# A change to a kernel

A Trainium2 kernel in Tile. Each change is traced through the code before it is run; then its result is given, and at the end why.

## The inputs

From the reference program:

~~~python
D_MODEL = 1024
BATCH = 1
SEQ = 2048
DEPTH = 1
DEC_BATCH = 8
DEC_SEQ = 16
PAST_LEN = 512
CHUNK = 64
HEAD_DIM = 64
N_FOX = 6
N_RWKV = 6
N_MEM = 4
W_FOX = N_FOX * HEAD_DIM
W_RWKV = N_RWKV * HEAD_DIM
W_MEM = N_MEM * HEAD_DIM
D_MIX = W_FOX + W_RWKV + W_MEM
N_MEM_TOK = 256
LORA_W = 32
LORA_A = 32
Q_BLOCK = 128
NORM_EPS = 1e-6
GN_EPS = 64e-5
FOX_COLS = 4 * W_FOX + N_FOX
RWKV_COLS = 4 * W_RWKV + LORA_W + LORA_A
MEM_COLS = 2 * W_MEM
N_IN = FOX_COLS + RWKV_COLS + MEM_COLS
kernel_name = "fox_rwkv7_memxattn_streaming_step"
_drawn_inputs = setup_inputs
def setup_inputs(seed: int = 0) -> dict:
    key = jax.random.key(seed)
    ks = iter(jax.random.split(key, 48))
    def nrm(shape, s=1.0):
        return s * jax.random.normal(next(ks), shape, jnp.float32)
    def gain(shape):
        return 1.0 + 0.05 * nrm(shape)
    return {
        "x_prompt": nrm((BATCH, SEQ, D_MODEL)),
        "x_sample": nrm((DEC_BATCH, DEC_SEQ, D_MODEL)),
        "mem_prompt": nrm((BATCH, N_MEM_TOK, D_MODEL)),
        "cache_fox_k": nrm((DEPTH, DEC_BATCH, PAST_LEN, N_FOX, HEAD_DIM)),
        "cache_fox_v": nrm((DEPTH, DEC_BATCH, PAST_LEN, N_FOX, HEAD_DIM)),
        "cache_fox_logf": jax.nn.log_sigmoid(2.0 + nrm((DEPTH, DEC_BATCH, PAST_LEN, N_FOX))),
        "cache_mem_k": nrm((DEPTH, DEC_BATCH, N_MEM_TOK, N_MEM, HEAD_DIM)),
        "cache_mem_v": nrm((DEPTH, DEC_BATCH, N_MEM_TOK, N_MEM, HEAD_DIM)),
        "state_rwkv": nrm((DEPTH, DEC_BATCH, N_RWKV, HEAD_DIM, HEAD_DIM), 0.3),
        "state_rwkv_shift": nrm((DEPTH, DEC_BATCH, 1, RWKV_COLS)),
        "norm_g": gain((DEPTH, D_MODEL)),
        "w_in": nrm((DEPTH, D_MODEL, N_IN), D_MODEL ** -0.5),
        "fox_q_g": gain((DEPTH, HEAD_DIM)),
        "fox_k_g": gain((DEPTH, HEAD_DIM)),
        "fox_b_f": 2.0 + 0.1 * nrm((DEPTH, N_FOX)),
        "rwkv_mu": jax.random.uniform(next(ks), (DEPTH, RWKV_COLS), jnp.float32, 0.1, 0.9),
        "rwkv_w0": -0.5 + 0.5 * nrm((DEPTH, W_RWKV)),
        "rwkv_w_up": nrm((DEPTH, LORA_W, W_RWKV), 0.3 * LORA_W ** -0.5),
        "rwkv_a0": 0.1 * nrm((DEPTH, W_RWKV)),
        "rwkv_a_up": nrm((DEPTH, LORA_A, W_RWKV), 0.5 * LORA_A ** -0.5),
        "rwkv_k_k": 0.85 + 0.05 * nrm((DEPTH, W_RWKV)),
        "rwkv_k_a": gain((DEPTH, W_RWKV)),
        "rwkv_r_k": 0.1 * nrm((DEPTH, W_RWKV)),
        "rwkv_gn_w": gain((DEPTH, W_RWKV)),
        "rwkv_gn_b": 0.01 * nrm((DEPTH, W_RWKV)),
        "mem_norm_g": gain((DEPTH, D_MODEL)),
        "w_mem_kv": nrm((DEPTH, D_MODEL, 2 * W_MEM), D_MODEL ** -0.5),
        "mem_q_g": gain((DEPTH, HEAD_DIM)),
        "mem_k_g": gain((DEPTH, HEAD_DIM)),
        "w_out": nrm((DEPTH, D_MIX, D_MODEL), D_MIX ** -0.5),
    }
def setup_inputs(seed=0):
    import zlib
    import numpy as np
    out = dict(_drawn_inputs(seed))
    spreads = {}
    factors = {'cache_fox_logf': 3.513,
     'fox_q_g': 21.475,
     'rwkv_k_k': 89.248,
     'rwkv_gn_w': 4.286,
     'rwkv_gn_b': 34.599,
     'mem_q_g': 21.369}
    for name, (base, spread) in spreads.items():
        noise = np.random.default_rng([zlib.crc32(name.encode()), seed]).standard_normal(out[name].shape)
        drawn = base * np.exp(spread * noise) if base else spread * noise
        out[name] = __import__('jax').numpy.asarray(drawn.astype(out[name].dtype))
    for name, factor in factors.items():
        out[name] = (out[name] * factor).astype(out[name].dtype)
    return out
~~~

## The kernel

This version passes the check below. Parts that the changes do not touch are left out, as marked.

~~~python
import collections
import math
from contextlib import ExitStack
import concourse.bass as bass
import concourse.tile as tile
from concourse import mybir
from concourse._compat import with_exitstack
F32 = mybir.dt.float32
F32R = mybir.dt.float32r
BF16 = mybir.dt.bfloat16
AF = mybir.ActivationFunctionType
ALU = mybir.AluOpType
# ... lines 13 to 22 left out
PMB, PSB, PB, ZB, GRP, LAG, NKB, BIG, POB, PTB = 2, 2, 14, 2, 4, 1, 4, 8, 1, 3
# ... lines 24 to 45 left out
def kernel_body(ctx: ExitStack, tc: tile.TileContext, I: dict, O: dict):
    nc = tc.nc
    V, S, G, PE, SY = nc.vector, nc.scalar, nc.gpsimd, nc.tensor, nc.sync
    VG = G if VGP else V
    def mm(out, lhsT, rhs, start=True, stop=True):
        PE.matmul(out, lhsT, rhs, start=start, stop=stop, skip_group_check=True)
    def tt(e, out, a, b, op):
        e.tensor_tensor(out=out, in0=a, in1=b, op=op)
    def stt(out, a, s, b, op0, op1):
        V.scalar_tensor_tensor(out=out, in0=a, scalar=s, in1=b, op0=op0, op1=op1)
    def ts(e, out, a, s1, s2, op0, op1):
        e.tensor_scalar(out=out, in0=a, scalar1=s1, scalar2=s2, op0=op0, op1=op1)
    def bc(ap, shape):
        while len(ap.shape) < len(shape):
            ap = ap.unsqueeze(len(ap.shape))
        return ap.to_broadcast(shape)
    M, A_, SUB, MAX = ALU.mult, ALU.add, ALU.subtract, ALU.max
# ... lines 63 to 77 left out
    ident = ct("ident", [128, 128])
    SY.dma_start(ident, I["ident"])
# ... lines 80 to 100 left out
    with ExitStack() as p1:
        c1 = pools(p1, "c1")
        rv = pools(p1, "rv")
# ... lines 104 to 117 left out
        vh = c1t("vh", [128, 24])
        HW0, HA0, NKK, HKK, HKA, OHKA, GW5, GB5 = 0, 3, 6, 9, 12, 15, 18, 21
        for dst, src, s1, s2 in ((HW0, V_W0, 0.5, 0.0), (HA0, V_A0, 0.5, 0.0), (NKK, V_KK, -1.0, 0.0),
                                 (HKK, V_KK, 0.5, 0.0), (HKA, V_KA, 0.5, 0.0), (OHKA, V_KA, -0.5, 1.0),
                                 (GW5, V_GNW, 0.5, 0.0), (GB5, V_GNB, 0.5, 0.0)):
            ts(V, vh[:, dst:dst + 3], vec[:, src:src + 3], s1, s2, M, A_)
# ... lines 124 to 134 left out
        WX = [c1t(f"WX_{j}", [128, 8 * 65], F32, ce) for j in range(1)]
        XT = [c1t(f"XT_{j}", [128, 8, 64], F32, ce) for j in range(2)]
        for j in range(2):
            G.memset(XT[j], 0.0)
        AD = c1t("AD", [128, 8, 128])
        G.memset(AD, 0.0)
        inv_d = [dt(f"inv{j}_d", [16, 4160]) for j in range(2)]
        for x in inv_d:
            SY.dma_start(x.rearrange("a b -> (a b)").rearrange("(p c) -> p c", c=1024), AD[0:65].rearrange("p c t -> p (c t)"))
        first16 = c1t("first16", [128, 1])
        pj = pools(p1, "pj", bufs=3, space=bass.MemoryType.PSUM)
        pg = pools(p1, "pg", bufs=2, space=bass.MemoryType.PSUM)
# ... lines 147 to 189 left out
        def prep_x(tok0, n, xtok, xT, gcol, tiles=None, between=lambda: None):
# ... lines 191 to 197 left out
            for t0, t1 in ((0, 2), (2, 5)) if first else ((0, nt),):
                c0, c1 = 128 * t0, 128 * t1
                if first:
                    m = c1 - c0
                    sqs = [rv.tile([128, 8, 256], F32, tag="gm", name="xsq", bufs=2)] if not t0 else [
                        rv.tile([128, 5, 384], F32, tag="gm", name="xsq", bufs=2), rv.tile([128, 3, 384], F32, tag="su", name="xsq2")]
                    pq = ps.tile([128, 512], F32, tag="ra", name="pq")
                    if not t0:
                        threes = [ws.tile([128, 2, 4, 256], F32, tag="hl", name="xraw").rearrange("p x a b -> p (x a b)")[
                            :, 0:1920].rearrange("p (k c) -> p k c", k=3) for _ in range(2)]
                        threes += [rv.tile([128, 1, 640], F32, tag=t_, name="xraw") for t_ in ("bk", "bt")]
# ... lines 209 to 231 left out
                for t in range(t0, t1):
                    mm(pb[:, 128 * t - c0:128 * t - c0 + 128], rsq[:, t:t + 1].to_broadcast([128, 128]), ident)
# ... lines 234 to 236 left out
                for k in range(KC):
# ... lines 238 to 243 left out
                    for r_, o, a, b in cuts:
                        stt(raw[:, a:b], raw[:, a:b], vec[:, gcol + k:gcol + k + 1], r_[:, a - o:b - o], M, M)
# ... lines 246 to 250 left out
        def shifted(source, m, ci, blocks, it, key):
            xs = (rv if key in "gv" else rw).tile([128, 513], F32, tag="xsk" if key == "l" else "xs" + key, name="xs" + key,
# ... lines 253 to 256 left out
            for off, n in blocks:
# ... lines 258 to 260 left out
                stt(xs[:m, off:off + npr], out[:m, :npr], om, xs[:m, off:off + npr], M, A_)
                if it == 3:
                    S.copy(sho[:m, ci, 8:9], out[:m, npr - 1:npr])
                if off + n > 512:
                    sp = out[:m, npr:n].rearrange("p (s t) -> p s t", t=16)
                    S.copy(sho[:m, ci, 0:8], sp[:, :, 15])
                    xss = (rv if key in "gv" else rw).tile([128, 128], F32, tag="xssk" if key == "l" else "xss" + key, name="xss" + key, bufs=3)
                    x3 = xss[:m, :].rearrange("p (s t) -> p s t", t=16)
                    S.activation(x3[:, :, 1:16], sp[:, :, 0:15], AF.Identity, scale=mu)
                    G.tensor_copy(x3[:, :, 0], shp[:m, ci, :])
                    stt(x3, sp, om, x3, M, A_)
            if it < 3:
                G.tensor_copy(carry[:m, ci:ci + 1], xs[:m, 512:513])
            return xs[:m, 0:512], xss
        def lora_in(sb, blocks, it):
            def turned_(off, n):
                pt = pj.tile([128, 512], F32, tag="pj", name="plo")
                for t in range(n // 128):
                    PE.transpose(pt[0:64, 128 * t:128 * t + 128], sb[:, off // 128 + t, :], ident)
                return pt
            xs, xss = shifted(turned_, 64, 12, blocks, it, "l")
            for src, off, n in ((xs, 0, 512), (xss, 512, 128)):
                if src is None:
                    continue
                for j in range(2):
                    tmp = rw.tile([32, 512], F32, tag=("e1", "e3")[j], name="ltmp")[:, :n]
                    S.activation(tmp, src[32 * j:32 * j + 32, :n], AF.Identity if j else AF.Tanh)
                    hi = LW[0:32, j, off:off + n]
                    V.tensor_copy(hi, tmp)
                    V.tensor_copy(LW[64:96, j, off:off + n], hi.bitcast(F32))
                    tt(V, LW[32:64, j, off:off + n], tmp, hi.bitcast(F32), SUB)
        state = {"n": 0}
        quarters = [(0, 0), (1, 1), (0, 1), (1, 0)]
        def at(h, a=0):
            return slice(64 * (h ^ a), 64 * (h ^ a) + 64)
        def per_head(sq, nt):
            pss = ps.tile([128, 512], F32, tag="ra", name="pss")
            for t in range(nt):
                for j in range(2):
                    mm(pss[64 * j:64 * j + 64, t:t + nt + 1:nt], sq[:, 128 * t + 64 * j:128 * t + 64 * j + 64],
                       bones[:, 0:128:64].bitcast(F32))
            r = sm.tile([128, 8], F32, tag="inv", name="inv")[:, :2 * nt]
            V.tensor_copy(r, pss[:, :2 * nt])
            return r
        def spread(out, r, nt):
            n = 2 * nt
            pt = ps.tile([128, 512], F32, tag="ra", name="spt")
            PE.transpose(pt[0:n, 0:128], r, ident)
            rr = sm.tile([8, 128], F32, tag="spr", name="spr", bufs=1)[:n]
            S.copy(rr, pt[0:n, 0:128])
            sp_d = dt("sp_d", [8, 128], bufs=4)
            SY.dma_start(sp_d[:n], rr)
            for h in range(2):
                SY.dma_start(out[at(h)], sp_d[nt * h:nt * h + nt].rearrange("t p -> (t p)").partition_broadcast(64))
        def rwkv_in(p, k, r, v, g, sample, tok0):
            n, seg, nseg, nch = (128, 16, 8, 2) if sample else (512, 64, 8, 8)
            j = state["n"] % 2
            state["n"] += 1
            ar, xtb, nt = AR0[j], XT[j], n // 128
            lo_ = 512 if sample else 0
            seg3 = lambda ap: ap.rearrange("p (s t) -> p s t", t=seg)
            ch3 = lambda ap: ap.rearrange("p (c t) -> p c t", t=64)
            col = lambda base: vh[:, base + p:base + p + 1]
            t_ = {}
            for nm in ("e1", "e2", "e3", "e5"):
                t_[nm] = rw.tile([128, 512], F32, tag=nm, name=nm)[:, :n]
            e1, e2, e3, e5 = (t_[x] for x in ("e1", "e2", "e3", "e5"))
            iw = e2
            S.activation(ar[:, 1, :n], k, AF.Square, scale=vec[:, V_KK + p:V_KK + p + 1])
            inv = per_head(ar[:, 1, :n], nt)
            V.tensor_scalar_max(inv, inv, 1e-24)
            V.reciprocal(inv, inv)
            zw = ps.tile([128, 512], F32, tag="ra", name="zw")
            mm(zw[:, :n], WUP[:, 0, 128 * p:128 * (p + 1)], LW[:, 0, lo_:lo_ + n])
            S.activation(e1, zw[:, :n], AF.Tanh, bias=col(HW0), scale=0.5)
            za = ps.tile([128, 512], F32, tag="ra", name="za")
            mm(za[:, :n], WUP[:, 1, 128 * p:128 * (p + 1)], LW[:, 1, lo_:lo_ + n])
            S.activation(e3, za[:, :n], AF.Tanh, bias=col(HA0), scale=0.5)
            S.activation(e5, g, AF.Tanh, scale=0.5)
            gt = g
            stt(gt, e5, 1.0, g, A_, M)
            ts(V, e1, e1, 0.5, 0.5, M, A_)
            V.tensor_tensor_scan(e2, reset[:, 512:640] if sample else reset[:, 0:512], e1, 0.0, M, A_)
            wx = WX[0][:, :nseg * (seg + 1)].rearrange("p (s t) -> p s t", t=seg + 1)
            V.memset(wx[:, :, 0:1], 1.0)
            S.activation(wx[:, :, 1:seg + 1], seg3(e2), AF.Exp, scale=-C0)
# ... lines 347 to 371 stand in the diff
            pbn = ps.tile([128, 512], F32, tag="ra", name="pbn")
            eh = rw.tile([128, 512], F32R, tag="e2", name="eh")[:, :n]
            el = rw.tile([128, 512], F32R, tag="e3", name="el")[:, :n]
            S.copy(eh, e1)
            tt(G, el, e1, eh.bitcast(F32), SUB)
            mm(pbn[:, :n], bones, eh, stop=False)
            mm(pbn[:, :n], bones, el, start=False)
            bv = rv.tile([128, 512], F32, tag="bv", name="bv", bufs=2)[:, :n]
# ... lines 380 to 391 stand in the diff
            for t in range(1, 15):
                w = tmp[:nl, :t * (15 - t)].rearrange("p (a b) -> p a b", b=15 - t)
                tt(V, w, bc(yt[:, 0:t, t:t + 1], [nl, t, 15 - t]),
                   yt[:, t:t + 1, t + 1:].to_broadcast([nl, t, 15 - t]), M)
                tt(V, yt[:, 0:t, t + 1:], yt[:, 0:t, t + 1:], w, A_)
            V.memset(yt.rearrange("p a b -> p (a b)")[:, 0:256:17], 1.0)
            SY.dma_start(diagonal(inv_d[j]), yt)
            for h in range(2):
                for q in (0, 32):
                    SY.dma_start(xd[64 * h + q:64 * h + q + 32, :nch], rows_of(inv_d[j], h)[q:q + 32, :, q:q + 32])
            return p, sample, n, nch, tok0, ar, xtb, xd, gm, wc, gt, bv, bk, v
        def rwkv_mid(p, sample, n, nch, tok0, ar, xtb, xd, gm, wc, gt, bv, bk, v):
            ch3 = lambda ap: ap.rearrange("p (c t) -> p c t", t=64)
            if sample:
                for h in range(2):
                    V.memset(xtb[64 * h:64 * h + 32, :nch, 32:64], 0.0)
            else:
# ... lines 409 to 419 stand in the diff
                        qq = slice(32 * q, 32 * q + 32)
                        mm(gp[qq, 8 + c, :], g1[qq, c, :], xd[qq, c, :])
                stt(xd[:, :, 16:32], gp[:, 8:16, 16:32], first16, xd[:, :, 16:32], M, A_)
                V.transpose(xt_, xd)
# ... lines 424 to 430 stand in the diff
                    for a in (0, 64):
                        mm(gp[a:a + 32, 8 + c, :], g1[a + 32:a + 64, c, :], xd[a + 32:a + 64, c, :])
                for a in (0, 64):
                    S.copy(xtb[a:a + 32, :, 32:64], gp[a:a + 32, 8:16, :])
            for q in range(4):
                qq = slice(32 * q, 32 * q + 32)
                S.copy(xtb[qq, :nch, 32 * (q % 2):32 * (q % 2) + 32], xd[qq, :nch, :])
            if sample:
                for h in range(2):
                    V.tensor_copy(gm[at(h), h, :nch, 0:64], ch3(ar[at(h), 0, :n]))
            for a in range(2):
                if sample:
                    for c in range(nch):
                        z = bk[:, c, a, :].rearrange("p (s t) -> p s t", t=16)
                        tt(G, z, z, bc(wc[:, 4 * c:4 * c + 4], [128, 4, 16]), M)
                else:
                    tt(G, bk[:, :, a, :], bk[:, :, a, :], bc(wc, [128, 8, 64]), M)
            bt = rv.tile([128, 2, 8, 64], F32, tag="bt", name="bt")
            two = rv.tile([128, 2, 1024], F32, tag="su", name="su")
            if sample:
                sS, um_so = (two[:, j].rearrange("p (c h s v) -> p c h s v", c=2, h=2, s=4) for j in range(2))
                uv = rv.tile([128, 2, 2, 64], F32, tag="x1", name="sU")
                for h in range(2):
                    for c in range(2):
                        SY.dma_start(sS[64 * h:64 * h + 64, c, h, :, :],
                                     I["stateT"][4 * c:4 * c + 4, 2 * p + h].rearrange("s k v -> k s v"))
            else:
# ... lines 458 to 488 stand in the diff
        def rwkv_scan(p, sample, n, nch, tok0, ar, xtb, gm, bt, wc, gt, bv, su):
            ch3 = lambda ap: ap.rearrange("p (c t) -> p c t", t=64)
            if sample:
                sS, uv, um_so = su
                um, so = um_so[:, 0], um_so[:, 1]
                py = ps.tile([128, 8, 64], F32, tag="sc", bufs=2, name="sy")
                m4 = seqm.unsqueeze(2).to_broadcast([128, 4, 64])
                for c in range(nch):
                    sc = ps.tile([128, 8, 64], F32, tag="sc", bufs=2, name="sc")
                    pp_, pS = (sc[:, a:a + 4, :].rearrange("p a b -> p (a b)") for a in (0, 4))
                    for h in range(2):
                        mm(pp_[at(h)], gm[:, h, c, 0:64], sS[:, c, h])
                    pb = sm.tile([128, 64], F32, tag="pb", name="pb_")
                    w = sm.tile([128, 4, 64], F32, tag="w4", name="w4", bufs=1)
                    tt(V, w, pp_.rearrange("p (s v) -> p s v", v=64), m4, M)
                    V.tensor_reduce(out=pb, in_=w.rearrange("p s v -> p v s"), op=A_, axis=AX.X)
                    pu = sc[:, 0, :]
                    for h in range(2):
                        mm(pu[at(h)], xtb[at(h), c, :], pb[at(h)])
                    for h in range(2):
                        (V.tensor_copy if h else S.copy)(uv[at(h), h, c, :], pu[at(h)])
                    for h in range(2):
                        tt(V, um[:, h], uv[:, h, c, :].unsqueeze(1).to_broadcast([128, 4, 64]), m4, M)
                    for h in range(2):
                        mm(pS[at(h)], bt[:, h, c, :], um[:, h])
                    for h in range(2):
                        rr = at(h)
                        w = sm.tile([128, 4, 64], F32, tag="w4", name="w4b", bufs=1)
                        tt(V, w[rr], sS[rr, c, h, :, :], bc(wc[rr, 4 * c:4 * c + 4], [64, 4, 64]), M)
                        tt(V, so[rr, c], w[rr], pS[rr].rearrange("p (s v) -> p s v", v=64), A_)
                    for h in range(2):
                        mm(py[at(h), c, :], uv[:, h, c, :], gm[:, h, c, 64:128])
                    for h in range(2):
                        for s in range(4):
                            mm(py[at(h), c, 16 * s:16 * s + 16], sS[at(h), c, h, s, :],
                               ar[at(h), 1, 64 * c + 16 * s:64 * c + 16 * s + 16], start=False)
                return p, sample, n, nch, tok0, gt, bv, py, so
            uv, zr = su
            za = rv.tile([128, 8, 64], F32, tag="za", name="za")
            for c0 in range(0, 8, 4):
                pz = pg.tile([128, 4, 2, 64], F32, tag="gr", bufs=2, name="pz")
                for c in range(4):
                    for h in range(2):
# ... lines 532 to 544 stand in the diff
                    for h in range(2):
                        S.copy(AD[at(h), :, at(h)], pz[at(h)])
            pS = ps.tile([128, 8, 64], F32, tag="sc", bufs=2, name="sc")
            for c in range(8):
                for h in range(2):
                    mm(pS[at(h), c, :], bt[:, h, c, :], uv[:, h, c, :], start=c == 0)
            py = ps.tile([128, 8, 64], F32, tag="sc", bufs=2, name="sy")
            for c in range(8):
                for h in range(2):
                    mm(py[at(h), c, :], uv[:, h, c, :], gm[:, h, c, 64:128], start=c == 0)
            st = rv.tile([128, 8, 64], F32, tag="st", name="st")
            cur, states = ST[:, p, :], []
            for c in range(8):
                states.append(cur)
                mm(pS[:, c, :], AD[:, c, :], cur, start=False)
                dst = st[:, c, :]
                stt(dst, cur, wc[:, c:c + 1], pS[:, c, :], M, A_)
                cur = dst
            for c in range(8):
                for h in range(2):
                    mm(py[at(h), c, :], states[c][at(h)], ya[at(h), c, :], start=False)
            G.tensor_copy(ST[:, p, :], cur)
            return p, sample, n, nch, tok0, gt, bv, py, None
        def rwkv_out(p, sample, n, nch, tok0, gt, bv, py, so):
            nt = n // 128
            two = rv.tile([128, 2, 512], F32, tag="bt", name="yd")
            ysb, sq = two[:, 0, :n], two[:, 1, :n]
            S.copy(ysb, py.rearrange("p c t -> p (c t)")[:, :n])
            yc = pg.tile([128, 512], F32, tag="gr", bufs=2, name="yc")[:, :n]
            mm(yc, centre, ysb)
            S.activation(sq, yc, AF.Square)
            S.copy(ysb, yc)
            r = per_head(sq, nt)
            rsqrt_small(r, r, 2 * nt, 1.0 / 64, GN_EPS)
            spread(sq, r, nt)
            stt(ysb, ysb, vh[:, GW5 + p:GW5 + p + 1], sq, M, M)
            stt(bv, bv, vh[:, GB5 + p:GB5 + p + 1], ysb, A_, A_)
            tt(V, bv, bv, gt, M)
            SY.dma_start(o_d[384 + 128 * p:384 + 128 * (p + 1), tok0:tok0 + n], bv)
            if sample:
                for c in range(2):
                    pt = pg.tile([128, 512], F32, tag="gr", bufs=2, name="pst")
                    for s in range(4):
                        PE.transpose(pt[0:64, 128 * s:128 * s + 128], so[:, c, s, :], ident)
                    sst = rv.tile([64, 4, 2, 64], F32, tag="gm", name="sst", bufs=2)
                    S.copy(sst, pt[0:64, :].rearrange("p (s h k) -> p s h k", h=2, k=64))
                    for h in range(2):
                        SY.dma_start(O["rs_s"][4 * c:4 * c + 4, 2 * p + h].rearrange("s v k -> v s k"), sst[:, :, h, :])
        GAIN = {"q": qg8[:, 0, :], "m": qg8[:, 1, :], "k": gains[:, 0, :], "K": gains[:, 1, :], "v": None, "V": None}
        def rows(ap, t0, nt):
            return ap[128 * t0:128 * (t0 + nt)].rearrange("(t p) c -> p t c", p=128)
        def targets(what, t, nt):
            if what in "KV":
                return [rows(x, t, nt) for x in ((mk_d, O["mk_p"]) if what == "K" else (mv_d, O["mv_p"]))]
            r = [rows({"q": q_d, "k": k_d, "v": v_d, "m": mq_d}[what], t, nt)]
            if what in "kv":
                r.append(rows(O[f"f{what}_s"], 0, 1) if t == 16 else rows(O[f"f{what}_p"], t, nt))
            return r
        def normed(o_, whats):
            nt, nh = o_.shape[1], o_.shape[2]
            sq = sm.tile([128, 8, 64], F32, tag="nsq", name="nsq", bufs=1)[:, :nt * nh]
            s4 = sq.rearrange("p (t h) d -> p t h d", h=nh)
            S.activation(s4, o_, AF.Square)
            r_ = sm.tile([128, 8], F32, tag="nr", name="nr")[:, :nt * nh]
            V.tensor_reduce(out=r_, in_=sq, op=A_, axis=AX.X)
            rsqrt_small(r_, r_, nt * nh, 1.0 / 64, EPS)
            tt(V, s4, o_, bc(r_.rearrange("p (t h) -> p t h", h=nh), [128, nt, nh, 64]), M)
            if len(set(whats)) == 1:
                whats = whats[:1]
            n = nh // len(whats)
            for j, w in enumerate(whats):
                tt(G, o_[:, :, n * j:n * j + n], s4[:, :, n * j:n * j + n],
                   GAIN[w].unsqueeze(1).unsqueeze(1).to_broadcast([128, nt, n, 64]), M)
        def put(out, parts, t0):
            nt, n = out.shape[1], len(parts)
            o_ = sm.tile([128, 512], F32, tag="qk", name="qk")[:, :128 * nt * n].rearrange("p (t c) -> p t c", t=nt)
            h4 = lambda ap: ap.rearrange("p t (h d) -> p t h d", d=64)
            whats = [w for w, _ in parts]
            S.copy(o_, out)
            n = sum(GAIN[w] is not None for w in whats)
            if n:
                normed(h4(o_[:, :, :128 * n]), whats[:n])
            spans_ = [(0, 2, parts[0])] if len(parts) == 2 and parts[1] == (whats[0], parts[0][1] + 128) else [
                (j, 1, x) for j, x in enumerate(parts)]
            for j, m, (w, c) in spans_:
# ... lines 630 to 649 left out
        def first_wide(hl, xk, nt, t0):
            sb = sm.tile([128, 512], F32, tag="gth", name="lsb")[:, :64 * nt].rearrange("p (t c) -> p t c", c=64)
            for a, m, out in token_major(hl, xk, nt, 198):
                t = 16 if a == 4 else t0 + a
                S.copy(sb[:, a:a + m], out[:, :, 128:192])
                tt(V, fl[:, t:t + m, :], out[:, :, 192:198], bf_b.unsqueeze(1).to_broadcast([128, m, 6]), A_)
                put(out[:, :, 0:128], [("m", 128)], t)
            return sb
        def gate(hl, c, dst, xk, blocks, tok0):
            for off, nb in blocks:
# ... lines 660 to 662 left out
                stt(th, th, 1.0, out[:, :nb], A_, M)
# ... lines 664 to 675 left out
        def constants():
# ... lines 677 to 682 left out
            stt(centre, bones.bitcast(F32), -1.0 / 64, ident, M, A_)
# ... lines 684 to 691 left out
        def forget():
# ... lines 693 to 705 left out
            for d_ in (15, 13, 11, 9, 7, 5, 3):
                stt(w[2], w[2], 1.0 / d_, w[1], A_, M)
            stt(w[2], w[2], 1.0, w[0], A_, M)
            V.tensor_scalar_min(lf, flf, 0.0)
            stt(lf, w[2], -2.0, lf, M, A_)
# ... lines 711 to 715 left out
            mm(pc[:, 96:192], one1.to_broadcast([128, 128]), lf[:, 0:96])
# ... lines 717 to 726 left out
            PE.transpose(pn[0:96, 0:128], nck.rearrange("p h t -> p (h t)"), ident)
# ... lines 728 to 735 left out
        def memory_x():
            tiles = [rw.tile([128, 2, 256], F32R, tag=t_, name="xm") for t_ in ("e1", "e2", "e3", "e5", "xsk", "xsr")]
            tiles.append(rv.tile([128, 2, 256], F32R, tag="xsg", name="xm", bufs=2))
            tiles.append(rv.tile([128, 2, 256], F32R, tag="bv", name="xm", bufs=2))
            memx.extend(prep_x(0, 256, I["mem"], I["memT"], V_MG, tiles))
        def last_columns():
            V.memset(sho[64:128, 12, :], 0.0)
            for c0 in range(0, 13, 4):
                cn = min(4, 13 - c0)
                pt = ps.tile([128, 512], F32, tag="ra", name="psh")
                for c in range(cn):
                    PE.transpose(pt[0:9, 128 * c:128 * c + 128], sho[:, c0 + c, :], ident)
# ... lines 748 to 760 left out
        for it in range(4):
# ... lines 762 to 780 left out
            for p in range(3):
                finish()
                cols = {}
                for two in ((("k", RW + 384, 3), ("r", RW, 0)), (("v", RW + 768, 6), ("g", RG, 9))):
                    hl = wd_load(*((c0 + 128 * p, 128) for _, c0, _ in two))
                    for j, (key, _, ci) in enumerate(two):
# ... lines 787 to 813 left out
        pt = ps.tile([128, 512], F32, tag="ra", name="pst")
        for p in range(3):
            PE.transpose(pt[0:64, 128 * p:128 * p + 128], ST[:, p, :], ident)
        sst = rv.tile([64, 6, 64], F32, tag="gm", name="sstp", bufs=2)
        S.copy(sst, pt[0:64, 0:384].rearrange("p (h k) -> p h k", k=64))
        SY.dma_start(O["rs_p"].rearrange("h v k -> v h k"), sst)
    with ExitStack() as p2:
# ... lines 821 to 840 left out
        S.copy(idr, ident)
        twos = c2t("twos", [128, 128])
        for j in range(4):
            jj = slice(32 * j, 32 * j + 32)
            ts(V, twos[jj].rearrange("p (a b) -> p a b", b=32), ident[jj, jj].unsqueeze(1).to_broadcast([32, 4, 32]), 2.0, None,
# ... lines 846 to 867 left out
        def turned_in(src, n):
            t_ = c2.tile([128, 4, 128], F32, tag="tok", name="tok", bufs=3)[:, :n // 128]
            SY.dma_start(t_, src.rearrange("(t p) c -> p t c", p=128))
            pt = qa.tile([128, 512], F32, tag="pt", bufs=PTB, name="pt")
            for t in range(n // 128):
                PE.transpose(pt[:, 128 * t:128 * t + 128], t_[:, t, :], ident)
# ... lines 874 to 877 left out
        def fox_keys(U, hp):
            cs = slice(128 * hp, 128 * hp + 128)
            U["K1"], U["K2"], U["vt"] = [], [], []
            def block(g0):
# ... lines 882 to 884 left out
                k1 = [at.tile([128, 512], F32R, tag="K1", name="K1", **more) for _ in range(2)]
                k2 = [at.tile([128, 512], F32R, tag="K2", name="K2", **more) for _ in range(2)]
# ... lines 887 to 908 left out
        def queries(U, q, qsrc, qb, hp, fox):
# ... lines 910 to 928 left out
            def fox_max(h, t, c0, nk):
                n = min(512, nk - c0)
                pm = (qb_.tile([128, 512], F32, tag="pm", name="pm", bufs=PMB) if hp or qb else
                      qa.tile([128, 512], F32, tag="pt", bufs=PTB, name="pm"))
                mm(pm[:, :n], q["Q1"][h][:, 128 * t:128 * t + 128], U["K1"][c0 // 512][h][:, :n])
                to = q["mx"][:, h, t, c0 // 512:c0 // 512 + 1]
                if c0 + n == nk:
                    V.tensor_tensor_reduce(out=pm[:, :n], in0=pm[:, :n], in1=mneg[:, 512 - n:], scale=1.0,
                                           scalar=-3.0e38, op0=A_, op1=MAX, accum_out=to)
                else:
                    V.tensor_reduce(out=to, in_=pm[:, :n], op=MAX, axis=AX.X)
            def mem_max(h, t):
                pm = qb_.tile([128, 512], F32, tag="pm", name="pm", bufs=PMB)
                for j in range(2):
                    mm(pm[:, 256 * j:256 * j + 256], q["Q1"][h][:, 128 * (t + j):128 * (t + j) + 128],
                       U["K1"][0][h])
                V.tensor_reduce(out=q["mx"][:, h, t:t + 2, 0], in_=pm.rearrange("p (t k) -> p t k", k=256), op=MAX,
# ... lines 946 to 958 left out
                pr = qa.tile([128, 512], F32, tag="pt", bufs=PTB, name="pr")
# ... lines 960 to 972 left out
        def attend(U, q, qb, hp, fox, gsrc, dst):
# ... lines 974 to 994 left out
            def values(kts):
# ... lines 996 to 1003 left out
                if kts[-1] == last - 1:
                    R["ob"] = lt.tile([128, 512], F32, tag="ob", name="ob")
                    S.copy(R["ob"], po)
                    if dst is None:
                        R["pd"] = qa.tile([128, 512], F32, tag="pt", bufs=PTB, name="pd")
                        for h in range(2):
                            mm(R["pd"][64 * h:64 * h + 64], one1.to_broadcast([128, 64]), R["z"][:, h])
# ... lines 1011 to 1018 left out
            def ending():
# ... lines 1020 to 1023 left out
                stt(R["ob"], rb, 0.5, R["ob"], M, M)
                U["ob"] = R["ob"]
            def sums():
# ... lines 1027 to 1031 left out
                pz = qa.tile([128, 512], F32, tag="pt", bufs=PTB, name="pz")
                mm(pz[:, 0:32], twos, zs)
                rc = wk.tile([32, 2, 32], F32, tag="rc", name="rc")
                V.reciprocal(rc[:, 0], pz[0:32, 0:32])
# ... lines 1036 to 1047 left out
        def sample(fox, hp):
# ... lines 1049 to 1053 left out
            def load():
# ... lines 1055 to 1067 left out
                pt = qa.tile([128, 512], F32, tag="pt", bufs=PTB, name="pt3")
                for j in range(1 + fox):
                    PE.transpose(pt[:, 128 * j:128 * j + 128], qt[:, j, :], ident)
# ... lines 1071 to 1088 left out
            def soft(h):
                hh, rr = 2 * hp + h, slice(64 * h, 64 * h + 64)
                pS = qb_.tile([128, 512], F32, tag="pm", name="pS3", bufs=PMB)
# ... lines 1092 to 1095 left out
                if fox:
                    V.tensor_tensor_reduce(out=sb[:, 0:512], in0=pS, in1=R["nbp"][:, h, :], scale=1.0, scalar=-3.0e38,
                                           op0=A_, op1=MAX, accum_out=st[:, 0:1])
                    pN = qb_.tile([128, 512], F32, tag="pm", name="pN3", bufs=PMB)
                    dg = R["D", h][:, 1920:2048]
                    ts(V, dg, ident, ncn_c[:, hh:hh + 1], None, M, ALU.bypass)
                    mm(pN[:, 0:128], R["qk"][rr, 0, :], R["qk"][rr, 1, :], stop=False)
                    mm(pN[:, 0:128], one1.to_broadcast([128, 128]), dg, start=False)
# ... lines 1104 to 1113 left out
            def turn(h):
                PT = R["PT", h] = (R["D", h][:, 1280:1920] if fox else R["D", h][:, 384:640]).rearrange("p (a b) -> p a b", b=128)
                for g0 in range(0, nall // 128, 4):
                    gn = min(4, nall // 128 - g0)
                    pt = qa.tile([128, 512], F32, tag="pt", bufs=PTB, name="pt3b")
                    for t in range(gn):
                        PE.transpose(pt[:, 128 * t:128 * t + 128], R["sb"][:, 128 * (g0 + t):128 * (g0 + t) + 128], ident)
                    S.copy(PT[:, g0:g0 + gn, :], pt[:, :128 * gn].rearrange("p (a b) -> p a b", b=128))
            def values():
                po = qa.tile([128, 512], F32, tag="pt", bufs=PTB, name="po3")
# ... lines 1124 to 1132 left out
                stt(R["gt"], po[:, 0:128], 0.5, R["gt"], M, M)
# ... lines 1134 to 1137 left out
            for h in range(2):
                r += [lambda f=f, h=h: f(h) for f in (masked, soft, turn)]
# ... lines 1140 to 1147 left out
        def out_weights(ks):
# ... lines 1149 to 1155 left out
            return W, [lambda k=k: load(k) for k in ks]
        def project(W, ks, t, xsrc, dst):
            n = len(ks)
            ts_ = slice(128 * t, 128 * t + 128)
            def load():
                ot = lt.tile([128, 3, 128], F32, tag="ot", name="ot", bufs=1)[:, :n]
                for a, k in enumerate(ks):
                    if a == 0 or k != ks[a - 1] + 1:
                        m = next((b for b in range(a + 1, n) if ks[b] != ks[b - 1] + 1), n) - a
# ... lines 1165 to 1170 left out
            def half(j):
                xt, oh = W["x", t], W["o", t]
                js = slice(512 * j, 512 * j + 512)
                py = qa.tile([128, 512], F32, tag="pt", bufs=PTB, name="py")
                for k in range(n):
                    for a, b in ((0, 0), (0, 1), (1, 0)):
                        mm(py, oh[:, a, k, :], W[ks[k]][:, b, js],
# ... lines 1178 to 1182 left out
        def project_last(W, held):
# ... lines 1184 to 1196 left out
            def split():
                ohs["held"] = hl = [lp.tile([128, 512], F32R, tag="P", name="hl", bufs=PB) for _ in range(2)]
                S.copy(hl[0], held["ob"])
                tt(V, hl[1], held["ob"], hl[0].bitcast(F32), SUB)
            def half(t, j, last):
                y, js = ys[t // 2][:, t % 2], slice(512 * j, 512 * j + 512)
                ks = (2,) if last else (1,)
                oh = [x[:, 128 * t:128 * t + 128] for x in ohs["held"]] if last else [ohs[t][:, a, 0, :] for a in range(2)]
                py = qa.tile([128, 512], F32, tag="pt", bufs=PTB, name="py")
                for k in ks:
                    for a, b in ((0, 0), (0, 1), (1, 0)):
                        mm(py, oh[a], W[k][:, b, js],
                           start=k == ks[0] and a + b == 0, stop=k == ks[-1] and a == 1)
# ... lines 1210 to 1223 left out
        for hp in range(2):
            samples += sample(False, hp)
        others = sum((sample(True, hp) for hp in range(3)), [])
# ... lines 1227 to 1248 left out
        at, mix = 0, []
# ... lines 1250 to 1254 left out
        for j, (_, main, nend) in enumerate(units):
# ... lines 1256 to 1276 left out
        for *_, f in mix:
            f()
    _arrange(nc, tc, pools)
_SEEN = {"PE": 55, "DVE": 35, "Activation": 35, "Pool": 80, "SP": 60}
# ... lines 1281 to 1295 left out
    def __call__(self, ctx, name, bufs=1, space=None):
# ... lines 1297 to 1302 left out
def _free(dims):
    n = 1
    for _, k in dims[1:]:
# ... lines 1306 to 1310 left out
        at = [off]
# ... lines 1312 to 1345 left out
class _Op:
    def __init__(self, i, eng):
# ... lines 1348 to 1353 left out
        if eng == "PE":
# ... lines 1355 to 1415 left out
def _program(nc):
# ... lines 1417 to 1419 left out
    history, deps, tiles, tile = {}, [], [], {}
    for k, i in enumerate(ins):
        use, dep = _touched(i), {}
# ... lines 1423 to 1438 left out
        tiles.append(sorted({n for _, n, t, _, _ in use if t is not None}))
    return ins, eng, cost, deps, tiles, tile
def _visits(prog):
    ins, eng, cost, deps, tiles, tile = prog
    node, nodes, run = [0] * len(ins), [], None
    for k, e in enumerate(eng):
        c = cost[k]
        if e == "PE" and c.plain and c.shape != (128, 128):
# ... lines 1447 to 1464 left out
        elif e == "PE":
            run = None
        node[k] = len(nodes)
        nodes.append(run if run is not None and run[0] == k and e == "PE" else [k])
# ... lines 1469 to 1482 left out
class _Array:
# ... lines 1484 to 1497 left out
    def run(self, c, ready):
        s, _ = self.starts(c, ready)
# ... lines 1500 to 1513 left out
class _Problem:
    def __init__(self, prog, runs, over):
        self.ins, self.eng, self.cost, deps, tiles, self.tile = prog
# ... lines 1517 to 1519 left out
        self.of = of = [self.eng[m[0]] for m in nodes]
        self.before = before = [sorted({node[j] for k in m for j in deps[k]} - {x}) for x, m in enumerate(nodes)]
        self.used = used = [sorted({n for k in m for n in tiles[k]}) for m in nodes]
        self.succ, self.soft, self.need = [[] for _ in nodes], [[] for _ in nodes], [len(d) for d in before]
# ... lines 1524 to 1537 left out
        self.after = [sorted({q for n in used[x] for q in over.get(pool[n], ())}) for x in range(count)]
        self.spent = [self.length([self.cost[k] for k in m], e) for m, e in zip(nodes, of)]
        self.below, gate = [0] * count, {}
        for x in range(count - 1, -1, -1):
            tail = 150 if of[x] == "PE" else 0
# ... lines 1543 to 1547 left out
    def seen(a, b):
        return (0 if a == "PE" else 15) if a == b != "SP" else _SEEN[b]
    @staticmethod
    def length(c, e):
        if e != "PE":
# ... lines 1553 to 1559 left out
    def emitted(self, weight):
        at, rank = 0, []
        for x in range(self.count):
            at += self.spent[x] if self.of[x] == "PE" else _STEP
# ... lines 1564 to 1568 left out
def _schedule(p, rank, stay, loose=()):
    nodes, cost, of, used, tile, pool, count = p.nodes, p.cost, p.of, p.used, p.tile, p.pool, p.count
# ... lines 1571 to 1573 left out
    free = dict.fromkeys(("PE", "DVE", "Activation", "Pool", "SP"), 0)
    array, held = _Array(), {"DVE": [], "Pool": []}
    ready, end, done, start = [0] * count, [0] * count, [False] * count, [0] * count
    released, alive, pooled, wire, base, order, why = {}, set(), {}, 0, 0, [], [[] for _ in nodes]
    cand = {e: [x for x in range(count) if not need[x] and of[x] == e] for e in free}
    def possible(x):
# ... lines 1580 to 1584 left out
        for n in used[x]:
            if n not in alive:
# ... lines 1587 to 1591 left out
                if n not in fresh:
                    if tag.rsplit("_", 2)[0] not in loose or len(free_at[tag]) <= j + 1:
# ... lines 1594 to 1596 left out
    while len(order) < count:
# ... lines 1598 to 1600 left out
        for e, xs in cand.items():
            b = None
            for x in xs:
# ... lines 1604 to 1606 left out
                if e == "PE":
# ... lines 1608 to 1619 left out
        _, _, x, e, s, r = best
# ... lines 1621 to 1639 left out
        elif e == "PE":
# ... lines 1641 to 1662 left out
        for z, t in [(z, s + 1) for z in p.soft[x]] + [(z, end[x] + p.seen(e, of[z])) for z in p.succ[x]]:
            ready[z] = max(ready[z], t if e != "PE" or of[z] != "PE" else s + 1)
# ... lines 1665 to 1669 left out
    for x in reversed(order):
        e = of[x]
        for j in p.before[x]:
            late[j] = min(late[j], late[x] - (1 if of[j] == e == "PE" else end[j] - start[j] + p.seen(of[j], e)))
        for j, at in why[x]:
            late[j] = min(late[j], late[x] - (at - start[j]))
    return total, start, late
def _arrange(nc, tc, pools):
    prog = _program(nc)
    runs = _visits(prog)
    p = _Problem(prog, runs, _overlaps(pools, prog[-1]))
    found = []
    for w, stay in _TRIES:
        rank = p.emitted(w)
        for _ in range(_AGAIN):
# ... lines 1685 to 1687 left out
    _, start = min(found, key=lambda x: x[0])
    at = {}
# ... lines 1690 to 1699 left out
    nc.cur_bb.bb.instructions = out + sorted(part, key=lambda x: at[x.name])
# ... lines 1701 to 1713 left out
def _layout(a):
# ... lines 1715 to 1749 left out
    out["ident"] = np.eye(128, dtype=f)
    it, tt = np.meshgrid(i % 64, i % 64, indexing="ij")
    causal = np.where(i[None, :] < 64, it < tt, it <= tt)
    same = it // 16 == tt // 16
# ... lines 1754 to 1778 left out
def kernel(**inputs):
# ... lines 1780 to 1783 left out
    return tuple(r.results[0][f"out_{n}"].reshape(s) for (n, _), s in zip(_OUTS, _SHAPES))
~~~

## The check

Each version is built for the chip and then run in the instruction-level simulator with its race detector on. The run must end, and the outputs must be finite and agree with the reference within bounds. A version can fail by a data race, a semaphore race, a deadlock, NaN or inf, wrong values, a read of memory that it has not written, or a refusal by the build. The simulator fills memory that was never written with NaN and refuses most reads of bytes that still belong to an earlier tile. Tile gives a tile its slot at its first write; tiles of one tag take their slots in the order in which the code first writes them, while other ready work may be reordered; a deadlock over slots is found when the kernel is built.

## Change 1, to the kernel above

~~~diff
--- before.py
+++ after.py
@@ -347,25 +347,41 @@
             S.activation(iw, e2, AF.Exp, scale=C0)
             wc = sm.tile([128, 8], F32, tag="wc", name="wc")
             V.tensor_copy(wc, wx[:, :, seg])
-            stt(seg3(ar[:, 0, :n]), seg3(k), col(NKK), wx[:, :, 0:seg], M, M)
+            gm = rv.tile([128, 2, 8, 128], F32, tag="gm", name="gm", bufs=2)
+            na = ar[:, 0, :n] if sample else gm[:, 0, 0:4, :].rearrange("p c t -> p (c t)")
+            stt(seg3(na), seg3(k), col(NKK), wx[:, :, 0:seg], M, M)
             spread(ar[:, 1, :n], inv, nt)
-            tt(V, ar[:, 0, :n], ar[:, 0, :n], ar[:, 1, :n], M)
+            if sample:
+                tt(V, na, na, ar[:, 1, :n], M)
+            else:
+                e4 = lambda ap, e: ap.rearrange("p (c e t) -> p c e t", e=2, t=64)[:, :, e, :]
+                for e in range(2):
+                    tt(V, e4(ar[:, 0, :], 1 - e), e4(na, e), e4(ar[:, 1, :], e), M)
             tt(V, seg3(ar[:, 1, :n]), seg3(r), wx[:, :, 1:seg + 1], M)
             ts(G, e5, e3, col(HKA), col(OHKA), M, A_)
             tt(G, e5, k, e5, M)
             stt(e3, e3, 1.0, iw, A_, M)
             bk = rv.tile([128, 8, 2, 64], F32, tag="bk", name="bk")
-            stt(bk[:, :nch, 0, :], ch3(k), vh[:, HKK + p:HKK + p + 1], ch3(e3), M, M)
-            tt(V, bk[:, :nch, 1, :], ch3(e5), ch3(iw), M)
+            if sample:
+                bs, ks, c4 = bk[:, :nch, 0, :], bk[:, :nch, 1, :], ch3
+            else:
+                b4 = bk.rearrange("p (c e) s t -> p c (e s) t", e=2)
+                bs, ks, c4 = b4[:, :, 1:3, :], b4[:, :, 0:4:3, :], lambda ap: ap.rearrange("p (c e t) -> p c e t", e=2, t=64)
+            stt(bs, c4(k), vh[:, HKK + p:HKK + p + 1], c4(e3), M, M)
+            tt(V, ks, c4(e5), c4(iw), M)
             tt(G, e1, r, e5, M)
             S.activation(e1, e1, AF.Identity, scale=vec[:, V_RK + p:V_RK + p + 1])
-            gm = rv.tile([128, 2, 8, 128], F32, tag="gm", name="gm", bufs=2)
+            blocks_ = ar.rearrange("p a (c t) -> p (a c) t", t=64)
             for c0 in range(0, nch, 4):
                 cn = min(4, nch - c0)
                 gp = [pg.tile([128, 4, 128], F32, tag="gr", bufs=2, name=f"gr{h}") for h in range(2)]
                 for c in range(c0, c0 + cn):
                     for h, a in quarters:
-                        mm(gp[h][at(h, a), c - c0, :], bk[at(h), c, a, :], ar[at(h), :, 64 * c:64 * c + 64])
+                        if sample:
+                            mm(gp[h][at(h, a), c - c0, :], bk[at(h), c, a, :], ar[at(h), :, 64 * c:64 * c + 64])
+                        else:
+                            o = c ^ 1
+                            mm(gp[h][at(a), c - c0, :], bk[at(h), c, a, :], blocks_[at(h), o:9 + c:8 + c - o, :])
                 for h in range(2):
                     tt(V, gm[:, h, c0:c0 + cn, :], gp[h][:, :cn, :],
                        maskG[:, 1 if sample else 0, :].unsqueeze(1).to_broadcast([128, cn, 128]), M)
@@ -380,12 +396,14 @@
             stt(bv, pbn[:, :n], 0.5, v, M, M)
             nl = 8 * nch
             xd = rv.tile([128, 8, 32], F32, tag="xd", name="xd", bufs=2)
-            rows_of = lambda t, h: t[nch * h:nch * h + nch, 0:4096].rearrange("c (r x) -> r c x", x=64)
+            rows_of = lambda t, h: (t[nch * h:nch * h + nch, 0:4096] if sample else t[1 - h:16:2, 0:4096]).rearrange(
+                "c (r x) -> r c x", x=64)
+            gmk = gm.rearrange("p h c x -> p (h c) x")
             diagonal = lambda t: t[:2 * nch].rearrange("a b -> (a b)").rearrange("(k z) -> k z", z=1040)[
                 :, 0:1024].rearrange("k (i x) -> k i x", x=64)[:, :, 0:16]
             ld = dt("ld", [16, 4160], bufs=2)
             for h in range(2):
-                SY.dma_start(rows_of(ld, h), gm[at(h), h, :nch, 0:64])
+                SY.dma_start(rows_of(ld, h), gm[at(h), h, :nch, 0:64] if sample else gmk[at(h), 1 - h::2, 0:64])
             yt = rw.tile([64, 16, 16], F32, tag="yt", name="yt")[:nl]
             SY.dma_start(yt, diagonal(ld))
             tmp = rw.tile([64, 56], F32, tag="ytmp", name="ytmp")
@@ -409,11 +427,12 @@
                 xt_ = rv.tile([128, 8, 32], F32, tag="x1", name="x1")
                 g1 = rv.tile([128, 8, 32], F32, tag="g1", name="g1")
                 V.transpose(xt_, xd)
+                gmk = gm.rearrange("p h c x -> p (h c) x")
                 gp = pg.tile([128, 16, 32], F32, tag="gr", bufs=2, name="gw")
                 for c in range(nch):
                     for q in range(4):
                         qq = slice(32 * q, 32 * q + 32)
-                        mm(gp[qq, c, :], gm[qq, q // 2, c, 32 * (q % 2):32 * (q % 2) + 32], xt_[qq, c, :])
+                        mm(gp[qq, c, :], gmk[qq, 2 * c + 1 - q // 2, 32 * (q % 2):32 * (q % 2) + 32], xt_[qq, c, :])
                 S.copy(g1, gp[:, 0:8, :])
                 for c in range(nch):
                     for q in range(4):
@@ -424,7 +443,7 @@
                 gp = pg.tile([128, 16, 32], F32, tag="gr", bufs=2, name="gx")
                 for c in range(nch):
                     for a in (0, 64):
-                        mm(gp[a + 32:a + 64, c, :], gm[a:a + 32, a // 64, c, 32:64], xt_[a:a + 32, c, :])
+                        mm(gp[a + 32:a + 64, c, :], gmk[a:a + 32, 2 * c + 1 - a // 64, 32:64], xt_[a:a + 32, c, :])
                 for a in (0, 64):
                     S.copy(g1[a + 32:a + 64], gp[a + 32:a + 64, 0:8, :])
                 for c in range(nch):
@@ -458,31 +477,42 @@
                 uv = two[:, 0].rearrange("p (h c v) -> p h c v", h=2, v=64)
                 zr = two[:, 1].rearrange("p (c a v) -> p c a v", a=2, v=64)
             turn = lambda to, src, h: mm(to, src, ident[at(h), at(h)])
-            pv = pg.tile([128, 8, 64], F32, tag="gr", bufs=2, name="pvt")
-            if not sample:
-                pa = pg.tile([128, 8, 64], F32, tag="gr", bufs=2, name="pat")
-            for c in range(nch):
-                for h in range(2):
-                    turn(pv[at(h, 1), c, :], v[at(h), 64 * c:64 * c + 64], h)
-                    if not sample:
-                        turn(pa[at(h), c, :], ar[at(h), 0, 64 * c:64 * c + 64], h)
-            for h in range(2):
-                S.copy(uv[at(h, 1), h], pv[at(h, 1), :nch])
-                if sample:
-                    S.copy(sS[at(h, 1), :, h], uv[at(h, 1), h].unsqueeze(2).to_broadcast([64, 2, 4, 64]))
-            if not sample:
-                S.copy(zr[:, :, 0, :], pa)
-                pm = pg.tile([128, 8, 64], F32, tag="gr", bufs=2, name="pmv")
+            if sample:
+                pv = pg.tile([128, 8, 64], F32, tag="gr", bufs=2, name="pvt")
                 for c in range(nch):
                     for h in range(2):
-                        mm(pm[at(h), c, :], gm[at(h, 1), h, c, 0:64], uv[at(h, 1), h, c, :])
+                        turn(pv[at(h, 1), c, :], v[at(h), 64 * c:64 * c + 64], h)
+                for h in range(2):
+                    S.copy(uv[at(h, 1), h], pv[at(h, 1), :nch])
+                    S.copy(sS[at(h, 1), :, h], uv[at(h, 1), h].unsqueeze(2).to_broadcast([64, 2, 4, 64]))
+                pt = [pg.tile([128, 8, 64], F32, tag="gr", bufs=2, name="pbt") for _ in range(2)]
+                for c in range(nch):
+                    for h, a in quarters:
+                        turn(pt[h][at(h, a), c, :], bk[at(h), c, a, :], h)
+                for h in range(2):
+                    S.copy(bt[:, h, :nch], pt[h][:, :nch])
+            else:
+                byh = lambda ap: ap.rearrange("p c (h v) -> p h c v", h=2)
+                pv = pg.tile([128, 4, 128], F32, tag="gr", bufs=2, name="pvt")
+                for c in range(4):
+                    PE.transpose(pv[:, c, :], v[:, 128 * c:128 * c + 128], ident)
+                for e in range(2):
+                    S.copy(uv[at(e), :, e::2, :], byh(pv)[at(e)])
+                pa = pg.tile([128, 4, 128], F32, tag="gr", bufs=2, name="pat")
+                for c in range(4):
+                    PE.transpose(pa[:, c, :], ar[:, 0, 128 * c:128 * c + 128], ident)
+                S.copy(zr[:, :, 0, :].rearrange("p (h c) v -> p h c v", h=2), byh(pa))
+                pm = pg.tile([128, 8, 64], F32, tag="gr", bufs=2, name="pmv")
+                for c in range(4):
+                    for h in range(2):
+                        for e in range(2):
+                            mm(pm[at(1 - e), 4 * h + c, :], gm[at(e), h, 2 * c + e, 0:64], uv[at(e), h, 2 * c + e, :])
                 V.tensor_copy(zr[:, :, 1, :], pm)
-            pt = [pg.tile([128, 8, 64], F32, tag="gr", bufs=2, name="pbt") for _ in range(2)]
-            for c in range(nch):
-                for h, a in quarters:
-                    turn(pt[h][at(h, a), c, :], bk[at(h), c, a, :], h)
-            for h in range(2):
-                S.copy(bt[:, h, :nch], pt[h][:, :nch])
+                for c0 in range(0, 8, 4):
+                    pt = pg.tile([128, 4, 128], F32, tag="gr", bufs=2, name="pbt")
+                    for c in range(4):
+                        PE.transpose(pt[:, c, :], bk[:, c0 + c].rearrange("p s t -> p (s t)"), ident)
+                    S.copy(bt[:, :, c0:c0 + 4, :], byh(pt))
             if sample:
                 return p, sample, n, nch, tok0, ar, xtb, gm, bt, wc, gt, bv, (sS, uv, um_so)
             return p, sample, n, nch, tok0, ar, xtb, gm, bt, wc, gt, bv, (uv, zr)
@@ -532,13 +562,14 @@
                         mm(pz[at(h), c], xtb[at(h), c0 + c, :], zr[at(h), c0 + c])
                 S.copy(za[:, c0:c0 + 4], pz[:, :, 0, :])
                 for h in range(2):
-                    (V.tensor_copy if h else S.copy)(uv[at(h), h, c0:c0 + 4], pz[at(h), :, 1, :])
+                    (V.tensor_copy if h else S.copy)(uv[at(h), c0 // 4, 1 - h::2, :], pz[at(h), :, 1, :])
             ya = rv.tile([128, 8, 64], F32, tag="ya", name="ya")
             for a in range(2):
                 pz = pg.tile([128, 8, 64], F32, tag="gr", bufs=2, name="pa")
                 for c in range(8):
+                    u = at(1 - c % 2)
                     for h in range(2):
-                        mm(pz[at(h), c, :], za[at(h), c, :], gm[at(h), h, c, 64:128] if a else bt[at(h), h, c, :])
+                        mm(pz[at(h), c, :], za[u, 4 * h + c // 2, :], gm[u, h, c, 64:128] if a else bt[u, h, c, :])
                 if a:
                     tt(V, ya, pz, ch3(ar[:, 1, :n]), A_)
                 else:
~~~

### Trace

1. The diff, hunk by hunk.
- Hunk 1: `gm` (tag "gm", bufs=2) is declared earlier, and `gm[:, 0, 0:4, :]` serves as scratch `na`. Neighbouring chunks of `ar[:, 0]` swap places. The b and k slots of `bk` alternate with chunk parity. The Gram matmuls write `gp[h][at(a)]` from a strided `blocks_` slice.
- Hunk 2: `rows_of` and the `ld` DMA take rows by parity through `gmk`. `inv_d` and `xd` follow.
- Hunks 3 and 4: lhsT of the "gw" and "gx" matmuls is indexed `2*c+1-half`.
- Hunk 5: the prompt path uses full 128×128 transposes into `pv`, `pa`, `pt` (tag "gr"), with new indices for `uv`, `zr`, `pm`, `bt`. The sample path keeps its operations.
- Hunk 6: a new `uv` destination, and the "pa" matmuls take their operands from `u = at(1 - c % 2)`.

2. Scratch in `gm`. `na` is 4×128 = 512 columns, written by `stt(seg3(na), ...)` and read by the two `tt` on e = 0, 1. The masked `tt(V, gm[:, h, c0:c0 + cn, :], ...)` overwrites it later, on the same tile and after those reads. No other "gm" tile is first written between the new and the old position. The callers (lines 787 to 813) are left out. The printed lines give no slot cycle.

3. Swap and Gram operand. `e4(ar[:, 0, :], 1 - e)` receives `e4(na, e)`, so a of chunk c sits at block `c ^ 1`. The shape of `AR0` is left out; the `e4` shapes agree at 512 columns, which puts r of chunk c at block 8+c.
- c=0: `1:9:7` gives blocks 1, 8.
- c=1: `0:10:9` gives 0, 9.
- c=6: `7:15:7` gives 7, 14.
- c=7: `6:16:9` gives 6, 15.
Each pair is a, then r, of chunk c, inside 16 blocks.

4. `bk` slots. `bs = b4[:, :, 1:3, :]` puts b of an even chunk in slot 1 and b of an odd chunk in slot 0. `ks = b4[:, :, 0:4:3, :]` puts k in the other slot. All four slots of a pair are written. With `gp[h][at(a)]`, b rows lie in half 1−c%2 and k rows in half c%2. The mask is built from `i % 64`, so it is alike in both halves. Each `gp[h]` is written from row tile `at(h)` only, so there is one row tile per bank. The `stt` now has four-dimensional views, with contiguous runs of 128 in `bs`. The Trainium skill does not say how many dims this instruction takes; the verdict does not rest on it.

5. Inverse layout. Call the partition half H. `gmk[at(H), 1 - H::2, 0:64]` takes indices k = 8·head + chunk with chunk parity 1−H, whose b rows are in half H by step 4. They go to `ld` rows `1 - H:16:2`, the same k, and the two DMAs fill all 16 rows before `diagonal(ld)`. Slot m of `xd` in half H is k = 2m+1−H: head m//4, chunk 2(m%4)+1−H.
- H=0: m=0 is head 0 chunk 1; m=4 is head 1 chunk 1.
- H=1: m=7 is k=14, head 1 chunk 6.
The indices `2 * c + 1 - q // 2` and `2 * c + 1 - a // 64` are this k. Rows and output quadrants of "gw" and "gx" are untouched, and `xtb` inherits the layout.

6. Transposes. `pv[:, c, :]` has chunk 2c+e on half e and columns (h, v). The copy lands it in `uv[at(e), :, e::2, :]`, shape [64, 2, 4, 64] on both sides, on the half that holds k. `pa` comes from the swapped `ar[:, 0]`, so half H holds chunk 2c+1−H, stored at `zr` slot 4h+c, which matches step 5. `bt[:, h, c]` is the transposed slot pair, b on half 1−c%2 as in `gm`. The scaling by `wc` covers both slots alike. Every tile is 4×128×4 = 2048 bytes, one bank, and fp32 in and out.

7. `pm`. `mm(pm[at(1 - e), 4 * h + c, :], gm[at(e), h, 2 * c + e, 0:64], uv[at(e), h, 2 * c + e, :])` reads only `uv` bytes written in step 6. Two row tiles share this bank. Do they meet in a quadrant? Rows 0–63 always write partitions 64–127, and rows 64–127 always write 0–63. The quadrants are disjoint, which closes it.

8. First scan loop. `pz[at(h), c]` pairs `xtb` and `zr` at the same slot, with row half equal to output half. The copy goes to `uv[at(H), c0 // 4, 1 - H::2, :]`: head c0//4, chunks 1−H, 3−H, 5−H, 7−H, the complement of step 6. `uv` is fully written before `pS` and `py` read all 128 partitions. `za[u, 4 * h + c // 2]` at c=0, h=0 is half 1, slot 0, chunk 0. At c=7, h=1 it is half 0, slot 7, chunk 7. The arithmetic matches the old version.

9. Banks in the "pa" loop. `pz` is [128, 8, 64] fp32, 2048 bytes, one bank. The matmuls in code order:
- c=0, h=0: rows 64–127 write partitions 0–63, columns 0–63.
- c=0, h=1: rows 64–127 write partitions 64–127.
- c=1, h=0: rows 0–63 write partitions 0–63, columns 64–127.
- c=1, h=1: rows 0–63 write partitions 64–127.
- c=7, h=1: rows 0–63 write partitions 64–127, after c=6 wrote them from rows 64–127.
Before the change the row half equalled `at(h)`, so each quadrant saw one row tile. Now every quadrant of the bank is written from both 64-row tiles, alternating with c.

10. Does anything keep those writes apart? The columns are disjoint, so no data dependency joins them, and two TensorE instructions get queue order alone from Tile. The Trainium skill, "TensorE: Matmul & The Clock Gate", states that matmuls start and end in program order but run at the same time when they sit in distinct row groups. The Trainium skill, "PSUM — Partial Sum Buffer", states that two TensorE writes from different row tiles of one tiling mode into one bank and quadrant collide, and that software must synchronise them. All inputs (`za`, `bt`, `gm`) are complete before the loop, so the sixteen matmuls are ready together. No semaphore and no second tile separates the parities, unlike the per-h `gp` tiles of step 4. `_arrange` is largely left out; its printed lines reorder instructions and show no wait. A reordering still leaves both row tiles in each quadrant. The conflict arises for a=0 and a=1, in the first prompt call of `rwkv_scan`.

11. Weighing. Indices, coverage and values close in steps 2 to 8, and the sample path keeps its operations. The four-dimensional `stt` is an open point that would show at the build, but no printed line makes it a fault. The one fault that follows from the code is the unordered pair of row tiles writing one PSUM bank and quadrant in the "pa" loop, present on every prompt unit. The forecast is a PSUM bank conflict reported as a data race.

Verdict before the run: it fails with a data race (chance of passing: 20 in 100).

### Result

The version failed with a data race.

~~~text
PsumBankConflict: PSUM bank conflict (core 0): PE WRITE(pa_1706) and the earlier PE WRITE(pa_1706) both use PSUM bank 4, partitions 0-31, and nothing orders them: the earlier instruction is PE instruction #960 and engine PE is only synchronized with PE instructions through #948. PSUM collision: two Tensor Engine matmuls from different row tiles (stationary operands at SBUF partitions 64 and 0, tiling mode 64x64) write the same PSUM bank quadrant (partitions 0-63 and 0-63) without ordering. The PE array runs different row tiles of one tiling mode concurrently; on trn2 this is NRT error 1004 (PSUM_COLLISION) at 4 or more fp32 columns per matmul and silently wrong sums at 1-2 columns.
Prior Instruction I-1707 :  PE Matmult wait:S[DVE_49]>=193 out=[dt.float32@pa_1706_set:[[512, 64], [1, 64]]] in=[dt.float32@bt_1635_set+65536:[[1024, 64], [1, 64]], dt.float32@za_1680_set+32768:[[512, 64], [1, 64]]] start_tensor_calc=True stop_tensor_calc=True tile_size=(64, 64) tile_position=(64, 0) 
Current Instruction I-1709 :  PE Matmult out=[dt.float32@pa_1706_set+64:[[512, 64], [1, 64]]] in=[dt.float32@bt_1635_set+64:[[1024, 64], [1, 64]], dt.float32@za_1680_set:[[512, 64], [1, 64]]] start_tensor_calc=True stop_tensor_calc=True tile_size=(64, 64) tile_position=(0, 0) 
~~~

## Trying a fix

Steps 9 and 10 found this. I-1707 is c=0 from row 64, I-1709 c=1 from row 0; both write `pa_1706`, bank 4. #960 is past #948. Each parity needs its own PSUM tile; other printed loops keep row tiles apart by bank or quadrant.

~~~diff
--- before.py
+++ after.py
@@ -566,14 +566,16 @@
             ya = rv.tile([128, 8, 64], F32, tag="ya", name="ya")
             for a in range(2):
-                pz = pg.tile([128, 8, 64], F32, tag="gr", bufs=2, name="pa")
+                pz = [pg.tile([128, 8, 64], F32, tag="gr", bufs=2, name="pa") for _ in range(2)]
                 for c in range(8):
                     u = at(1 - c % 2)
                     for h in range(2):
-                        mm(pz[at(h), c, :], za[u, 4 * h + c // 2, :], gm[u, h, c, 64:128] if a else bt[u, h, c, :])
+                        mm(pz[c % 2][at(h), c, :], za[u, 4 * h + c // 2, :], gm[u, h, c, 64:128] if a else bt[u, h, c, :])
                 if a:
-                    tt(V, ya, pz, ch3(ar[:, 1, :n]), A_)
+                    for e in range(2):
+                        tt(V, ya[:, e::2, :], pz[e][:, e::2, :], ch3(ar[:, 1, :n])[:, e::2, :], A_)
                 else:
                     for h in range(2):
-                        S.copy(AD[at(h), :, at(h)], pz[at(h)])
+                        for e in range(2):
+                            S.copy(AD[at(h), e::2, at(h)], pz[e][at(h), e::2, :])
             pS = ps.tile([128, 8, 64], F32, tag="sc", bufs=2, name="sc")
             for c in range(8):
~~~

Even chunks come only from rows 64–127 into one bank, odd chunks only from rows 0–63 into the other. The strided readers take only written columns and together cover all eight chunks. The pair fills both `gr` slots, as the two `gp` and old `pbt` tiles did, and is read before the next pair, so a slot deadlock is unlikely. The left-out scheduler, or a later fault that the conflict hid, remains the main risk. Chance of passing: 84 in 100.

The patched version passed the check.

The run confirms one tile per chunk parity: the check passes, though the patched version was not run on a chip. The patch cures the fault, since each `pz` tile of the "pa" loop now has one row tile, and every hunk of the change stays. It gives up one overlap: the two tiles of a pass fill both `gr` slots, so each tile of the a=1 pass waits for the readers of an a=0 tile. No other printed place needs mending.

## Why change 1 failed

The rule is the one that step 10 names: different row tiles of one tiling mode may not write one bank and quadrant at the same time, even at disjoint columns, and software has to order them. Before the change `za[at(h), c, :]` and `bt[at(h), h, c, :]` gave each output half a single row tile. On a chip, overlapping writes at 64 fp32 columns per matmul would raise error 1004.

The trace in hindsight. The forecast was right. Step 9 decided it by listing both row tiles on one output half, and step 10 supplied the rule; both hold. Step 3 rested on the left-out shape of `AR0`, step 2 on the left-out callers, step 10 on the left-out `_arrange`. The build accepted the four-dimensional `stt` of step 4 and found no slot cycle over "gm". The patched version keeps the lines of steps 2 to 8, so its pass supports their indices, in the simulator only. That a=1 conflicts too follows from the code; the failing run stopped at a=0.

To carry over. When a change decouples the start partition of a matmul's operands from the start partition of its output, list for each PSUM tile which row tiles write each quadrant. Two different row tiles of one tiling mode in one bank and quadrant need separate PSUM tiles, separate quadrants, or a wait or an explicit drain between them, even where their columns are disjoint.
